# A change to a kernel

A Trainium2 kernel in raw Bass. Each change is traced through the code before it is run; then its result is given, and at the end why.

## The inputs

From the reference program:

~~~python
D_MODEL = 1024
BATCH = 1
SEQ = 128
DEPTH = 2
DEC_BATCH = 1
DEC_SEQ = 256
PAST_LEN = 128
GRID_W = 64
NA_W = D_MODEL // 4
NA_HEADS = 4
NA_DH = NA_W // NA_HEADS
NA_WIN_R = 8
NA_WIN_C = 16
DF_W = D_MODEL // 4
DF_HEADS = 4
DF_DV = DF_W // DF_HEADS
DF_DQK = DF_DV // 2
ML_W = D_MODEL // 2
ML_HEADS = 4
ML_DH = ML_W // ML_HEADS
ML_CHUNK = 128
MIX_W = NA_W + DF_W + ML_W
IN_COLS = 3 * NA_W + 2 * DF_HEADS * 2 * DF_DQK + DF_W + 4 * ML_W + 4 * ML_HEADS
N_EXPERTS = 32
TOP_K = 4
D_EXPERT = D_MODEL // 4
D_SHARED = D_EXPERT
ROUTED_SCALE = 2.5
ROPE_BASE = 10000.0
Q_BLOCK = 128
EPS = 1e-6
kernel_name = "hybrid_na_mlstm_diffattn_moe_dit_step"
F32 = jnp.float32
~~~

The reference program's inputs, by name, type and shape:

~~~text
x_prompt: float32 [1, 128, 1024]
x_sample: float32 [1, 256, 1024]
cache_na_k: float32 [1, 2, 4, 128, 64]
cache_na_v: float32 [1, 2, 4, 128, 64]
cache_df_k: float32 [1, 2, 4, 2, 128, 32]
cache_df_v: float32 [1, 2, 4, 128, 64]
state_ml_C: float32 [1, 2, 2, 4, 128, 128]
state_ml_n: float32 [1, 2, 2, 4, 128]
state_ml_m: float32 [1, 2, 2, 4]
c: float32 [1, 1024]
c_ctx: float32 [1024]
w_ada: float32 [2, 1024, 6144]
b_ada: float32 [2, 6144]
g_norm1: float32 [2, 1024]
g_norm2: float32 [2, 1024]
w_in: float32 [2, 1024, 3600]
w_out: float32 [2, 1024, 1024]
na_qn: float32 [2, 64]
na_kn: float32 [2, 64]
na_rpb: float32 [2, 4, 15, 31]
df_qn: float32 [2, 32]
df_kn: float32 [2, 32]
df_lam: float32 [2, 4, 32]
df_subln: float32 [2, 64]
ml_gate_b: float32 [2, 4, 4]
ml_outn: float32 [2, 128]
w_router: float32 [2, 1024, 32]
b_router: float32 [2, 32]
w_exp1: float32 [2, 32, 1024, 256]
w_exp3: float32 [2, 32, 1024, 256]
w_exp2: float32 [2, 32, 256, 1024]
w_sh1: float32 [2, 1024, 256]
w_sh3: float32 [2, 1024, 256]
w_sh2: float32 [2, 256, 1024]
~~~

## The kernel

This version passes the check below. Parts that the changes do not touch are left out, as marked.

~~~python
from contextlib import ExitStack
import concourse.bass as bass
import numpy as np
from concourse import mybir
F32 = mybir.dt.float32
F32R = mybir.dt.float32r
I32 = mybir.dt.int32
U32 = mybir.dt.uint32
HIGH_BITS = 0xFFFFF000
ALU = mybir.AluOpType
ACT = mybir.ActivationFunctionType
AX = mybir.AxisListType
P = 128
DEPTH, D = 2, 1024
DEPTH_RUN = DEPTH
KC = D // P
T = 3
GRID_W = 64
NAH, NAD = 4, 64
DFH, DFD, DFV = 4, 32, 64
# ... lines 21 to 23 left out
NE, TOPK, DE = 32, 4, 256
ROUTED_SCALE = 2.5
EPS = 1e-6
WIN_C = 16
RPB_R, RPB_C = 15, 31
NEG = -1e30
# ... lines 30 to 51 stand in the diff
        row = (t * P + p) // GRID_W
# ... lines 53 to 69 stand in the diff
def round_high(eng, out, in_):
    return eng.tensor_copy(hi(out), in_)
class Chain:
    def __init__(self, eng, sem, base=0):
        self.eng, self.sem, self.n, self.base = eng, sem, 0, base
    def __call__(self, ins):
        self.n += 1
        ins.then_inc(self.sem, 1)
        self.eng.wait_ge(self.sem, self.base + self.n)
        return ins
def program(nc, A, O, debug=None):
    with ExitStack() as top:
        top.enter_context(nc.allow_non_contiguous_dma(reason="a few short vectors are loaded across partitions"))
        def sb(name, shape, dt=F32, ctx=top):
            return ctx.enter_context(nc.sbuf_tensor(name, shape, dt))
# ... lines 85 to 89 left out
        def end_section():
            nc.all_engine_barrier()
# ... lines 92 to 98 stand in the diff
        gate = sb("gate", [P, 2, D])
        small = sb("small", [P, 256])
        npass = sb("npass", [P, 1], I32)
        nhalf = small[:, 0:8]
        ssq, rstd = small[:, 32:35], small[:, 36:39]
        PS = top.enter_context(nc.psum_tensor("PS", [P, 8, 512], F32))
        ident = cst[:, C_ID:C_ID + P]
        ones = cst[:, C_ONES:C_ONES + P]
        NRING = 12
        landed = [sem(f"slot_landed{i}") for i in range(NRING)]
        slot_used = sem("slot_used")
        loaded = sem("small_loaded")
# ... lines 111 to 116 left out
        N = {k: sem(k) for k in (
# ... lines 118 to 121 left out
            "att_tr", "att_ev", "sc_mm", "nm_ready", "ex_ready", "w_ready", "pt_mm", "pt_ev",
            "pv_mm", "pv_ev", "exin", "exout", "mix_df", "mqk_tr", "mqk_ev", "st_mm", "st_ev",
# ... lines 124 to 130 stand in the diff
        S = N
# ... lines 132 to 136 left out
        with ExitStack() as sec:
            ring = sb("ring0", [P, NRING, SLOTF], ctx=sec)
# ... lines 139 to 141 left out
            ccol = sb("ccol", [P, KC, 2], ctx=sec)
            mstage = sb("mstage", [P, 64], ctx=sec)
            NB = 12
# ... lines 145 to 151 stand in the diff
                    sp.dma_start(x[:, 1:3, :], A["x_sample"][0].rearrange("(t p) d -> p t d", p=P)).then_inc(loaded, 16)
                    n = 0
                    for l in range(DEPTH):
                        for b in range(NB):
                            for half in range(2):
                                if n >= NRING:
                                    sp.wait_ge(slot_used, n - NRING + 1)
                                src = A["w_ada"][l, half * 512:(half + 1) * 512, b * 512:(b + 1) * 512]
# ... lines 160 to 163 left out
                def _(pool):
                    pool.memset(nhalf, -0.5).then_inc(chain_p, 1)
                    for l in range(DEPTH):
                        for t in range(2):
                            for r2 in range(2):
                                for h in range(NAH):
                                    r = 2 * t + r2
                                    base = A["na_rpb"][l, h]
                                    src = bass.AP(tensor=base.tensor,
# ... lines 173 to 285 left out
        LATE = 2
# ... lines 287 to 292 stand in the diff
                attT = sb("attT", [P, 8, 512], ctx=sec)
# ... lines 294 to 306 left out
                R = sb("R", [4, T, 2, 2, P], ctx=sec)
# ... lines 308 to 345 left out
                def values_of(batch, m):
                    t, kind = batch
                    at, ck, h = (512, 1, m) if kind == "na" else (1280, 3, 2 * int(kind[2]) + m)
# ... lines 349 to 353 left out
                with nc.Block() as block:
                    @block.sync
                    def _(sp):
                        for at, n, name in ((B_NAG, 64, "na_qn"), (B_NAG + 64, 64, "na_kn"), (B_DFG, 32, "df_qn"),
                                            (B_DFG + 32, 32, "df_kn"), (B_SUB, 64, "df_subln"), (B_OUT, 128, "ml_outn"),
                                            (B_BR, 32, "b_router")):
                            sp.dma_start(prm[:, at:at + n], bcast(A[name][l], n)).then_inc(loaded, 16)
                        sp.dma_start(prm[:, B_GB:B_GB + 16], bcast(A["ml_gate_b"][l], 16)).then_inc(loaded, 16)
# ... lines 362 to 367 stand in the diff
                                sp.wait_ge(slot_used, n - NSA + 1)
                        sp.dma_start(ring[:, 0, 0:128].rearrange("p (c n) -> p c n", c=KC),
                                     A["w_in"][l, :, 3584:3600].rearrange("(c p) n -> p c n", p=P)).then_inc(landed[0], 16)
                        n = 1
                        for w, groups in (("w_in", 7), ("w_out", 2)):
                            for gr in range(groups):
                                for half in range(2):
                                    slot_free()
                                    src = A[w][l, half * 512:(half + 1) * 512, gr * 512:(gr + 1) * 512]
# ... lines 377 to 380 left out
                    def _(pool):
# ... lines 382 to 408 left out
                        for i in range(2):
                            pool.wait_ge(S["ms_ready"], 2 + i)
                            pool.tensor_tensor(ms2, ms2, nhalf[:, 0:1].to_broadcast([P, 12]), ALU.pow).then_inc(S["r_ready"], 1)
# ... lines 412 to 416 left out
                    @block.scalar
# ... lines 418 to 424 stand in the diff
                        act.activation(e1, e1, ACT.Ln, bias=ones[:, 0:1]).then_inc(S["exout"], 1)
                        def proj_evac(u, g, t):
                            act.wait_ge(S["proj_mm"], u + 1)
                            dst = {3: tok[:, t, 512:1024], 4: p[:, t, 1536:2048], 6: p[:, t, 2048:2560],
                                   5: vaug[:, t, :, 0:MLD]}.get(g)
                            if dst is None:
                                dst = p[:, t, g * 512:(g + 1) * 512]
                            src = PS[:, u % 2, :]
                            if g == 5:
                                src = src.rearrange("p (h d) -> p h d", h=4)
# ... lines 435 to 506 left out
                    def _(pe):
# ... lines 508 to 580 left out
                            def turn(j):
                                m = f + j
                                if m >= 2:
                                    pe.wait_ge(S["pt_ev"], m - 1)
                                if kind == "na":
                                    pe.wait_ge(S["ex_ready"], 4 * i + j + 1)
                                else:
                                    pe.wait_ge(S["w_ready"], 2 * sum(b[1] != "na" for b in BATCHES[:i]) + j + 1)
                                src = (W2 if kind == "na" else W1)[:, j, :]
                                for c in range(nc_):
                                    mm = pe.transpose(PS[:, 6 + m % 2, c * P:(c + 1) * P], src[:, c * P:(c + 1) * P], ident)
                                mm.then_inc(S["pt_mm"], 1)
# ... lines 593 to 628 left out
                        for t in range(T):
                            for j in range(2):
                                for h in range(MLH):
                                    src = tok[:, t, 512 + h * P:512 + (h + 1) * P] if j == 0 else p[:, t, 1536 + h * P:1536 + (h + 1) * P]
# ... lines 633 to 640 left out
                        def spread(i):
                            t, d = ML_ORDER[i]
# ... lines 643 to 649 stand in the diff
                        spread(0)
# ... lines 651 to 687 left out
                        for j in range(2):
                            for t in range(T):
# ... lines 690 to 692 left out
                                for half in range(2):
                                    s = (n + half) % NSA
                                    pe.wait_ge(landed[s], 16 * ((n + half) // NSA + 1))
                                    for c in range(4):
                                        k = half * 4 + c
                                        mm = pe.matmul(PS[:, 4 + o % 2, :], hT[:, k, t * P:(t + 1) * P],
                                                       ring[:, s, c * 512:(c + 1) * 512], start=(k == 0), stop=(k == 7))
                                mm.then_inc(S["out_mm"], 1)
                            n += 2
                    @block.vector
# ... lines 703 to 709 stand in the diff
                        dve.memset(vaug[:, :, :, MLD], 1.0).then_inc(chain_v, 1)
# ... lines 711 to 718 left out
                        dve.tensor_tensor(f, e2, e1, ALU.subtract).then_inc(S["lf_ready"], 1)
# ... lines 720 to 726 stand in the diff
                            v(dve.tensor_copy(R[:, t].rearrange("p d k n -> p (d k n)"), PS[0:4, 5 + t, :]))
# ... lines 728 to 742 left out
                        dve.tensor_tensor(diag, sm[0:4, 400:412, None].to_broadcast([4, 12, 4]),
                                          cst[0:4, None, C_ID:C_ID + 4].to_broadcast([4, 12, 4]), ALU.mult).then_inc(S["rows_v"], 1)
# ... lines 745 to 748 left out
                        v(dve.tensor_reduce(ms[:, 0:24], nq.rearrange("p (g d) -> p g d", d=NAD), AX.X, ALU.add))
                        v(dve.tensor_reduce(ms[:, 24:72], dq.rearrange("p (g d) -> p g d", d=DFD), AX.X, ALU.add))
                        v(dve.tensor_scalar(ms[:, 0:24], ms[:, 0:24], 1.0 / NAD, EPS, ALU.mult, ALU.add))
# ... lines 752 to 758 stand in the diff
                            v(dve.tensor_tensor(na, na, ms[:, 8 * t:8 * t + 8, None].to_broadcast([P, 8, NAD]), ALU.mult))
                            na = p[:, t, 0:512].rearrange("p (a h d) -> p a h d", a=2, h=4)
                            gn_ = prm[:, B_NAG:B_NAG + 128].rearrange("p (a d) -> p a d", a=2)
                            v(dve.tensor_tensor(na, na, gn_[:, :, None, :].to_broadcast([P, 2, 4, NAD]), ALU.mult))
                            df = p[:, t, 768:1280].rearrange("p (g d) -> p g d", d=DFD)
                            v(dve.tensor_tensor(df, df, ms[:, 24 + 16 * t:40 + 16 * t, None].to_broadcast([P, 16, DFD]), ALU.mult))
                            df = p[:, t, 768:1280].rearrange("p (a h d) -> p a h d", a=2, h=8)
                            gd = prm[:, B_DFG:B_DFG + 64].rearrange("p (a d) -> p a d", a=2)
                            ins = dve.tensor_tensor(df, df, gd[:, :, None, :].to_broadcast([P, 2, 8, DFD]), ALU.mult)
                            if t == 0:
# ... lines 769 to 782 stand in the diff
                        c3 = cols.rearrange("p q (n h) -> p q n h", h=4)
                        g3 = arg.rearrange("p q (n h) -> p q n h", h=4)
                        v(dve.scalar_tensor_tensor(arg[:, 0, :], cols[:, 2, :], -1.0, cols[:, 1, :], ALU.mult, ALU.subtract))
                        v(dve.tensor_tensor(g3[:, 1], mprev, c3[:, 1], ALU.subtract))
                        v(dve.tensor_tensor(g3[:, 2], c3[:, 0], mlast, ALU.subtract))
                        dve.tensor_tensor(g3[:, 3], mprev, mlast, ALU.subtract).then_inc(S["exin"], 1)
# ... lines 789 to 852 left out
                        for i, (t, d) in enumerate(ML_ORDER):
                            td = 2 * t + d
                            dve.wait_ge(S["mb_mm"], i + 1)
                            X = tmp[:, :, 0:P]
# ... lines 857 to 864 stand in the diff
                                dve.tensor_tensor(wk[:, :].rearrange("p (h n) -> p h n", h=4),
                                                  p[:, t, 1536:2048].rearrange("p (h n) -> p h n", h=4),
                                                  arg4(2, td)[:, :, None].to_broadcast([P, 4, P]), ALU.mult).then_inc(S["wk_ready"], 1)
                            dve.wait_ge(S["e_ready"], i + 1)
                            dve.wait_ge(S["st_ev"], T)
                            dve.tensor_tensor(num[:, :, 0:P], X, ST[:, t, :].rearrange("p (h n) -> p h n", h=4), ALU.mult).then_inc(S["s_ready"], 1)
# ... lines 871 to 934 left out
            with ExitStack() as layer:
# ... lines 936 to 938 left out
                posm = sb("posm", [P, T, NE + 2], ctx=layer)
                wts = sb("wts", [P, T, NE + 2], ctx=layer)
                with ExitStack() as sec:
# ... lines 942 to 1091 left out
                            dve.wait_ge(S["sh_done"], T)
# ... lines 1093 to 1105 stand in the diff
                    hidT = sb("hidTC", [P, 2, 2, P], ctx=sec)
# ... lines 1107 to 1201 stand in the diff
                                    return pe.matmul(out, hi(al), hi(wh), start=False, stop=last)
# ... lines 1203 to 1248 stand in the diff
                                            pe.wait_ge(S["sc_ev"], 6 * g + q)
# ... lines 1250 to 1328 stand in the diff
                        end_section()
# ... lines 1330 to 1367 left out
    A = {n[3:]: nc.dram_tensor(n, a.shape, mybir.dt.from_np(a.dtype), kind="ExternalInput").ap() for n, a in arrays.items()}
# ... lines 1369 to 1372 left out
~~~

## The check

Each version is built for the chip and then run in the instruction-level simulator with its race detector on. The run must end, and the outputs must be finite and agree with the reference within bounds. A version can fail by a data race, a semaphore race, a deadlock, NaN or inf, wrong values, a read of memory that it has not written, or a refusal by the build. The simulator fills memory that was never written with NaN and refuses most reads of bytes that still belong to an earlier tile. The race detector takes semaphore waits and drains, with what follows from them, as order. Queue order serves between TensorE's matmuls and transposes, except in the row-tile case below; on another engine it does not order a compute instruction's write after an earlier compute instruction's read, whatever the distance. It also counts as data races, when nothing orders them, two engines on one PSUM bank and 32-partition quadrant, reads included; two matmuls from different row tiles of one tiling mode into one bank and quadrant; and two Pool instructions in which different Q7 cores both read or both write the same 16 partitions, the cores being counted from each operand's start partition. A wait on an engine's compute instruction covers its earlier compute instructions. Most reads of SBUF or PSUM bytes last written under another tensor's name are refused, padding included.

## Change 1, to the kernel above

~~~diff
--- before.py
+++ after.py
@@ -30,22 +30,23 @@
 SLOTS = P
 GROUP = 4
 SLOTF = 2048
-C_ID, C_IOTA, C_TRIU, C_ONES, C_MF, C_MB = 0, 128, 256, 384, 512, 640
-C_COL, C_COS, C_SIN, C_LAM, C_SEL, C_SELC, C_N = 768, 832, 896, 960, 964, 1476, 1732
+C_ID, C_IOTA, C_TRIU, C_ONES, C_TAB = 0, 128, 256, 384, 512
+T_MF, T_MB, T_COL, T_COS, T_SIN, T_LAM, T_SEL, T_N = 0, 128, 256, 320, 384, 448, 452, 964
 B_NAG, B_DFG, B_SUB, B_OUT, B_GB, B_BR, B_LAM, B_N = 0, 128, 192, 256, 384, 400, 432, 560
 def constants():
-    c = np.zeros((P, C_N), np.float32)
+    c = np.zeros((P, C_TAB + T_N), np.float32)
+    tab = c[:, C_TAB:]
     p = np.arange(P)
     c[:, C_ID:C_ID + P] = np.eye(P)
     c[:, C_IOTA:C_IOTA + P] = p[None, :]
     c[:, C_TRIU:C_TRIU + P] = p[:, None] < p[None, :]
     c[:, C_ONES:C_ONES + P] = 1.0
-    c[:, C_MF:C_MF + P] = np.where(p[:, None] <= p[None, :], 0.0, 1e30)
-    c[:, C_MB:C_MB + P] = np.where(p[:, None] >= p[None, :], 0.0, 1e30)
+    tab[:, T_MF:T_MF + P] = np.where(p[:, None] <= p[None, :], 0.0, 1e30)
+    tab[:, T_MB:T_MB + P] = np.where(p[:, None] >= p[None, :], 0.0, 1e30)
     col = p % GRID_W
     first = np.clip(col - WIN_C // 2, 0, GRID_W - WIN_C)
     k = np.arange(GRID_W)
-    c[:, C_COL:C_COL + GRID_W] = np.where((k >= first[:, None]) & (k < first[:, None] + WIN_C), 0.0, NEG)
+    tab[:, T_COL:T_COL + GRID_W] = np.where((k >= first[:, None]) & (k < first[:, None] + WIN_C), 0.0, NEG)
     nf = DFD // 4
     inv = 1.0 / (10000.0 ** (np.arange(nf, dtype=np.float32) / nf))
     for t in range(2):
@@ -53,17 +54,15 @@
         for a, pos in enumerate((row, col)):
             ang = pos.astype(np.float32)[:, None] * inv
             at = t * DFD + a * 2 * nf
-            c[:, C_COS + at:C_COS + at + nf] = c[:, C_COS + at + nf:C_COS + at + 2 * nf] = np.cos(ang)
-            c[:, C_SIN + at:C_SIN + at + nf] = -np.sin(ang)
-            c[:, C_SIN + at + nf:C_SIN + at + 2 * nf] = np.sin(ang)
+            tab[:, T_COS + at:T_COS + at + nf] = tab[:, T_COS + at + nf:T_COS + at + 2 * nf] = np.cos(ang)
+            tab[:, T_SIN + at:T_SIN + at + nf] = -np.sin(ang)
+            tab[:, T_SIN + at + nf:T_SIN + at + 2 * nf] = np.sin(ang)
     for layer in range(DEPTH):
         lam_init = 0.8 - 0.6 * np.exp(-0.3 * layer)
-        c[:, C_LAM + 2 * layer] = lam_init
-        c[:, C_LAM + 2 * layer + 1] = 1.0 - lam_init
+        tab[:, T_LAM + 2 * layer] = lam_init
+        tab[:, T_LAM + 2 * layer + 1] = 1.0 - lam_init
     for h in range(MLH):
-        c[h, C_SEL + h * P:C_SEL + (h + 1) * P] = 1.0
-    for i in range(2):
-        c[i, C_SELC + i * P:C_SELC + (i + 1) * P] = 1.0
+        tab[h, T_SEL + h * P:T_SEL + (h + 1) * P] = 1.0
     return c
 def hi(ap):
     return ap.bitcast(F32R)
@@ -92,7 +91,7 @@
             nc.gpsimd.dma_reset(range(sems[0].num, sems[-1].num + 1))
             nc.gpsimd.sem_clear(range(sems[0].num, sems[-1].num + 1))
             nc.all_engine_barrier()
-        cst = sb("cst", [P, C_N])
+        cst = sb("cst", [P, C_TAB])
         x = sb("x", [P, T, D])
         prm = sb("prm", [P, B_N])
         mcol = sb("mcol", [P, 64])
@@ -124,7 +123,7 @@
             "mb_mm", "mb_free", "d_ready", "e_ready", "s_ready", "wk_ready", "num_mm", "num_ev", "upd_mm",
             "c_ready", "ml_done", "sig_e", "mix_ready", "mix_tr", "mix_ev", "out_mm", "x_done",
             "rt_mm", "rt_e", "rt_s", "mask_ready", "pos_mm", "back_tr", "back_ev", "total_mm", "route_done",
-            "cut_v", "cut_p", "low_v", "low_p", "he_ev", "ga_mm", "gs_mm", "gs_ev", "pb_ready", "silu", "hid_ready",
+            "cut_v", "cut_p", "cut_s", "low_v", "low_p", "ga_mm", "ga_ev", "gs_ev", "pb_ready", "silu", "hid_ready",
             "ht_mm", "ht_ev", "hidT_low", "y_high", "y_low", "sc_ev",
             "sh_mm", "sh_silu", "sh_hid", "sh_tr", "sh_trev", "sh_down", "sh_done",
         )}
@@ -145,7 +144,7 @@
             with nc.Block() as block:
                 @block.sync
                 def _(sp):
-                    sp.dma_start(cst[:, :], A["consts"]).then_inc(loaded, 16)
+                    sp.dma_start(cst[:, :], A["consts"][:, 0:C_TAB]).then_inc(loaded, 16)
                     sp.dma_start(ccol[:, :, 0], A["c_ctx"].rearrange("(c p) -> p c", p=P)).then_inc(loaded, 16)
                     sp.dma_start(ccol[:, :, 1], A["c"][0].rearrange("(c p) -> p c", p=P)).then_inc(loaded, 16)
                     sp.dma_start(x[:, 0, :], A["x_prompt"][0]).then_inc(loaded, 16)
@@ -287,6 +286,7 @@
         with nc.Fori(0, DEPTH_RUN) as l:
             with ExitStack() as sec:
                 tok = sb("tokA", [P, T, D], ctx=sec)
+                tab = sb("tab", [P, T_N], ctx=sec)
                 ring = sb("ringA", [P, NSA, SLOTF], ctx=sec)
                 hT = sb("hT", [P, KC, T * P], ctx=sec)
                 p = sb("p", [P, T, 2560], ctx=sec)
@@ -362,6 +362,7 @@
                         sp.dma_start(prm[:, B_LAM:B_LAM + 128], bcast(A["df_lam"][l], 128)).then_inc(loaded, 16)
                         sp.dma_start(mcol[:, :], mcold[l]).then_inc(loaded, 16)
                         sp.dma_start(m0, A["state_ml_m"][0, l].rearrange("r h -> h r")).then_inc(loaded, 16)
+                        sp.dma_start(tab[:, :], A["consts"][:, C_TAB:C_TAB + T_N]).then_inc(loaded, 16)
                         n = 0
                         def slot_free():
                             if n >= NSA:
@@ -418,7 +419,7 @@
                     def _(act):
                         a = Chain(act, chain_s)
                         norm_act(act, 0)
-                        act.wait_ge(loaded, 16 * 11)
+                        act.wait_ge(loaded, 16 * 12)
                         norm_ev_act(act, 0, hT)
                         act.wait_ge(S["exin"], 1)
                         a(act.activation(e1, e1, ACT.Exp, scale=-1.0))
@@ -643,7 +644,7 @@
                             if i >= 2:
                                 pe.wait_ge(S["mb_free"], i - 1)
                             for h in range(MLH):
-                                mm = pe.matmul(PS[:, 3 + i % 2, h * P:(h + 1) * P], cst[0:4, C_SEL + h * P:C_SEL + (h + 1) * P],
+                                mm = pe.matmul(PS[:, 3 + i % 2, h * P:(h + 1) * P], tab[0:4, T_SEL + h * P:T_SEL + (h + 1) * P],
                                                R[:, t, d, 1, :], start=True, stop=True)
                             mm.then_inc(S["mb_mm"], 1)
                         pe.wait_ge(S["st_ev"], T)
@@ -703,7 +704,7 @@
                     def _(dve):
                         v = Chain(dve, chain_v)
                         norm_dve(dve)
-                        dve.wait_ge(loaded, 16 * 11)
+                        dve.wait_ge(loaded, 16 * 12)
                         norm_ev_dve(dve, 0, hT)
                         dve.memset(zrow, 0.0).then_inc(chain_v, 1)
                         v.n += 1
@@ -720,7 +721,7 @@
                         lam = prm[:, B_LAM:B_LAM + 128].rearrange("p (a b d) -> p a b d", a=2, b=2)
                         v(dve.tensor_tensor(lam[:, :, 0, :], lam[:, :, 0, :], lam[:, :, 1, :], ALU.mult))
                         v(dve.tensor_reduce(lamt[:, 0:2], lam[:, :, 0, :], AX.X, ALU.add))
-                        v(dve.tensor_copy(small[:, 102:104], cst[:, bass.ds(C_LAM + 2 * l, 2)]))
+                        v(dve.tensor_copy(small[:, 102:104], tab[:, bass.ds(T_LAM + 2 * l, 2)]))
                         v(dve.tensor_scalar(prm[:, B_SUB:B_SUB + 64], prm[:, B_SUB:B_SUB + 64], small[:, 103:104], None, ALU.mult))
                         for t in range(T):
                             dve.wait_ge(S["rows_tr"], t + 1)
@@ -752,7 +753,7 @@
                         dve.tensor_scalar(ms[:, 24:72], ms[:, 24:72], 1.0 / DFD, EPS, ALU.mult, ALU.add).then_inc(S["ms_ready"], 1)
                         bv = bias[:, :, :, :].rearrange("p t h (j k) -> p (t h j) k", k=64)
                         dve.wait_ge(loaded2, 16 * 10)
-                        v(dve.tensor_tensor(bv, bv, cst[:, None, C_COL:C_COL + 64].to_broadcast([P, 32, 64]), ALU.add))
+                        v(dve.tensor_tensor(bv, bv, tab[:, None, T_COL:T_COL + 64].to_broadcast([P, 32, 64]), ALU.add))
                         dve.wait_ge(S["r_ready"], 1)
                         for t in range(T):
                             na = p[:, t, 0:512].rearrange("p (g d) -> p g d", d=NAD)
@@ -769,14 +770,14 @@
                                 ins.then_inc(S["qk_ready"], 1)
                                 continue
                             v(ins)
-                            co, si = C_COS + (t - 1) * DFD, C_SIN + (t - 1) * DFD
+                            co, si = T_COS + (t - 1) * DFD, T_SIN + (t - 1) * DFD
                             xr = p[:, t, 768:1280].rearrange("p (g r s f) -> p g r s f", r=2, s=2, f=8)
                             yr = wkr = tmp.rearrange("p a b -> p (a b)")[:, 0:512].rearrange("p (g r s f) -> p g r s f", r=2, s=2, f=8)
                             for s_ in range(2):
-                                sn = cst[:, si:si + DFD].rearrange("p (r s f) -> p r s f", r=2, s=2)[:, None, :, s_, :]
+                                sn = tab[:, si:si + DFD].rearrange("p (r s f) -> p r s f", r=2, s=2)[:, None, :, s_, :]
                                 v(dve.tensor_tensor(yr[:, :, :, s_, :], xr[:, :, :, 1 - s_, :], sn.to_broadcast([P, 16, 2, 8]), ALU.mult))
                             df = p[:, t, 768:1280].rearrange("p (g d) -> p g d", d=DFD)
-                            v(dve.tensor_tensor(df, df, cst[:, None, co:co + DFD].to_broadcast([P, 16, DFD]), ALU.mult))
+                            v(dve.tensor_tensor(df, df, tab[:, None, co:co + DFD].to_broadcast([P, 16, DFD]), ALU.mult))
                             dve.tensor_tensor(p[:, t, 768:1280], p[:, t, 768:1280], tmp.rearrange("p a b -> p (a b)")[:, 0:512],
                                               ALU.add).then_inc(S["qk_ready"], 1)
                         mprev, mlast = bcs[:, :, 0, :], bcs[:, :, 1, :]
@@ -857,8 +858,8 @@
                             v(dve.tensor_tensor(X, PS[:, 3 + i % 2, :].rearrange("p (h n) -> p h n", h=4),
                                                 col4(0, td)[:, :, None].to_broadcast([P, 4, P]), ALU.subtract))
                             dve.sem_inc(S["mb_free"], 1)
-                            mask = C_MF if d == 0 else C_MB
-                            dve.tensor_tensor(X, X, cst[:, None, mask:mask + P].to_broadcast([P, 4, P]), ALU.max).then_inc(S["d_ready"], 1)
+                            mask = T_MF if d == 0 else T_MB
+                            dve.tensor_tensor(X, X, tab[:, None, mask:mask + P].to_broadcast([P, 4, P]), ALU.max).then_inc(S["d_ready"], 1)
                             if i < 4:
                                 if i:
                                     dve.wait_ge(S["upd_mm"], i)
@@ -1093,13 +1094,12 @@
                     end_section()
                 passes = nc.values_load(npass[0:1, 0:1], min_val=1, max_val=T)
                 with ExitStack() as sec:
-                    NR = 4
-                    ring = sb("ringC", [P, NR, SLOTF], ctx=sec)
+                    raw = sb("raw", [P, 3, SLOTF], ctx=sec)
                     high = sb("high", [P, 3, SLOTF], ctx=sec)
                     low = sb("low", [P, 3, SLOTF], ctx=sec)
-                    Pb = sb("Pb", [P, 2, T, SLOTS], ctx=sec)
+                    Pb = sb("Pb", [P, 2, T, 2 * SLOTS], ctx=sec)
                     PTb = sb("PTb", [P, GROUP, T * P], ctx=sec)
-                    hTe = sb("hTe", [P, 2, KC, SLOTS], ctx=sec)
+                    hTe = sb("hTe", [P, 12, 2, 2 * SLOTS], ctx=sec)
                     gs = sb("gs", [P, 2], ctx=sec)
                     sg = sb("sgC", [P, DE], ctx=sec)
                     hid = sb("hidC", [P, DE], ctx=sec)
@@ -1107,95 +1107,115 @@
                     yh = sb("yh", [P, GROUP, D], ctx=sec)
                     yl = sb("yl", [P, GROUP, D], ctx=sec)
                     NG = NE // GROUP
-                    GS = 3 * GROUP
+                    LOADS = (32, 32, 16)
+                    CV, CP = 3, 1
                     wcol = lambda c: bass.ds(c, 1)
-                    CV, CP = 3, 1
-                    loads = lambda s: 16 * sum(2 if i % 3 < 2 else 1 for i in range(s % NR, s + 1, NR))
-                    loads_group = lambda s: loads(s % NR + GS - NR)
-                    def cut_done(eng, g, s):
-                        e, k = GROUP * g + s // 3, s % 3
+                    def block_of(pair, k):
+                        return 4 * (pair % 2) + k if k < 4 else 4 + k
+                    def cut_done(eng, e, k):
                         if k == 1:
                             eng.wait_ge(S["low_p"], e + 1 + CP)
                         else:
                             eng.wait_ge(S["low_v"], 2 * e + (1 if k == 0 else 2) + CV)
+                    def products_done(eng, e, k):
+                        eng.wait_ge(slot_used, 3 * e + k + 4)
                     with nc.Fori(0, passes) as _pass:
                         with nc.Block() as block:
                             @block.sync
                             def _(sp):
                                 with sp.Fori(0, NG) as g:
                                     for j in range(GROUP):
+                                        e = GROUP * g + j
                                         for k in range(3):
-                                            s = 3 * j + k
-                                            r = s % NR
-                                            cut_done(sp, g, s - NR)
-                                            e = GROUP * g + j
+                                            cut_done(sp, e - 1, k)
                                             if k < 2:
                                                 rows = slice(k * 512, (k + 1) * 512)
-                                                dst = ring[:, r, :].rearrange("p (c w n) -> p c w n", c=4, w=2)
+                                                dst = raw[:, k, :].rearrange("p (c w n) -> p c w n", c=4, w=2)
                                                 for w in range(2):
                                                     sp.dma_start(dst[:, :, w, :], A[("w_exp1", "w_exp3")[w]][l, e, rows, :]
-                                                                 .rearrange("(c p) n -> p c n", p=P)).then_inc(landed[r], 16)
+                                                                 .rearrange("(c p) n -> p c n", p=P)).then_inc(landed[k], 16)
                                             else:
-                                                sp.dma_start(ring[:, r, :].rearrange("p (c n) -> p c n", c=2),
-                                                             A["w_exp2"][l, e].rearrange("(c p) n -> p c n", p=P)).then_inc(landed[r], 16)
+                                                sp.dma_start(raw[:, k, :].rearrange("p (c n) -> p c n", c=2),
+                                                             A["w_exp2"][l, e].rearrange("(c p) n -> p c n", p=P)).then_inc(landed[k], 16)
                             @block.gpsimd
                             def _(pool):
-                                def rest(e, s):
+                                def rest(e):
                                     pool.wait_ge(S["cut_p"], e + 1)
-                                    pool.tensor_tensor(hi(low[:, 1, :]), ring[:, s % NR, :], high[:, 1, :], ALU.subtract).then_inc(S["low_p"], 1)
-                                def step(g, last=False):
-                                    for j in range(GROUP):
-                                        e = GROUP * g + j
-                                        if not (last and j == GROUP - 1):
-                                            rest(e + 1, 3 * j + 4)
+                                    pool.tensor_tensor(hi(low[:, 1, :]), raw[:, 1, :], high[:, 1, :], ALU.subtract).then_inc(S["low_p"], 1)
                                 pool.sem_inc(S["low_p"], CP)
-                                rest(0, 1)
-                                with pool.Fori(0, NG - 1) as g:
-                                    step(g)
-                                step(NG - 1, last=True)
+                                with pool.Fori(0, NE) as e:
+                                    rest(e)
                             @block.scalar
                             def _(act):
-                                def take(quad, n):
-                                    act.wait_ge(S["ga_mm"], n)
-                                    for part in range(2):
-                                        act.activation(hi(hTe[:, part, 4 * quad:4 * quad + 4, :].rearrange("p c n -> p (c n)")),
-                                                       PS[:, part, :], ACT.Copy).then_inc(S["he_ev"], 1)
+                                def take(pair, k, n):
+                                    act.wait_ge(S["ga_mm"], n + 1)
+                                    act.activation(hi(hTe[:, block_of(pair, k)].rearrange("p a n -> p (a n)")), PS[:, k % 2, :],
+                                                   ACT.Copy).then_inc(S["ga_ev"], 1)
+                                def turned(j, n):
+                                    act.wait_ge(S["pt_mm"], n)
+                                    act.activation(gs[:, j % 2:j % 2 + 1], PS[:, 4, 384:385], ACT.Copy).then_inc(S["gs_ev"], 1)
+                                    act.activation(hi(PTb[:, j, :]), PS[:, 4, 0:T * P], ACT.Copy).then_inc(S["pt_ev"], 1)
+                                def cut_down(e):
+                                    act.wait_ge(landed[2], LOADS[2] * (e + 1))
+                                    products_done(act, e - 1, 2)
+                                    act.activation(hi(high[:, 2, :]), raw[:, 2, :], ACT.Copy).then_inc(S["cut_s"], 1)
                                 def step(g, last=False):
                                     for j in range(GROUP):
                                         e = GROUP * g + j
                                         more = not (last and j == GROUP - 1)
-                                        act.wait_ge(slot_used, 3 * e + 5)
+                                        pair = j // 2 + 1
+                                        k0 = 4 * (j % 2)
+                                        gathering = not (last and pair == 2)
+                                        products_done(act, e, 1)
                                         act.activation(sg[:, :], PS[:, 2, 0:DE], ACT.Silu).then_inc(S["silu"], 1)
-                                        if more:
-                                            take(0, 2 * e + 3)
+                                        if gathering:
+                                            take(pair, k0, 16 * g + 8 * pair + k0)
+                                        if j < GROUP - 1:
+                                            turned(j + 1, e + 2)
                                         act.wait_ge(S["ht_mm"], e + 1)
                                         act.activation(hi(hidT[:, 0, :, :].rearrange("p b n -> p (b n)")), PS[:, 3, 0:DE], ACT.Copy).then_inc(S["ht_ev"], 1)
-                                        act.wait_ge(S["pt_mm"], e + 1)
-                                        act.activation(hi(PTb[:, j, :]), PS[:, 4, 0:T * P], ACT.Copy).then_inc(S["pt_ev"], 1)
-                                        act.wait_ge(slot_used, 3 * e + 6)
+                                        if gathering:
+                                            take(pair, k0 + 1, 16 * g + 8 * pair + k0 + 1)
+                                            take(pair, k0 + 2, 16 * g + 8 * pair + k0 + 2)
+                                        products_done(act, e, 2)
                                         act.activation(hi(yh[:, j, :].rearrange("p (b n) -> p b n", b=2)), PS[:, 5:7, :], ACT.Copy).then_inc(S["y_high"], 1)
+                                        if gathering:
+                                            take(pair, k0 + 3, 16 * g + 8 * pair + k0 + 3)
                                         if more:
-                                            take(1, 2 * e + 4)
-                                take(0, 1)
-                                take(1, 2)
+                                            cut_down(e + 1)
+                                        if more and j == GROUP - 1:
+                                            act.wait_ge(S["sc_mm"], 6 * g + 6)
+                                            turned(0, e + 2)
+                                act.wait_ge(landed[2], LOADS[2])
+                                act.activation(hi(high[:, 2, :]), raw[:, 2, :], ACT.Copy).then_inc(S["cut_s"], 1)
+                                for k in range(KC):
+                                    take(0, k, k)
+                                turned(0, 1)
                                 with act.Fori(0, NG - 1) as g:
                                     step(g)
                                 step(NG - 1, last=True)
                             @block.tensor
                             def _(pe):
                                 pe.sem_inc(slot_used, 3)
-                                def gather(quad, b):
+                                def gather(pair, k, n):
+                                    if isinstance(n, int) and n < 2:
+                                        pass
+                                    else:
+                                        pe.wait_ge(S["ga_ev"], n - 1)
                                     for part, src in enumerate((tokh, tokl)):
-                                        for kk in range(4):
-                                            k = 4 * quad + kk
-                                            for c in range(T):
-                                                mm = pe.matmul(PS[:, part, kk * P:(kk + 1) * P], hi(src[:, c, k * P:(k + 1) * P]),
-                                                               hi(Pb[:, b, c, :]), start=(c == 0), stop=(c == T - 1))
+                                        for c in range(T):
+                                            mm = pe.matmul(PS[:, k % 2, part * 256:(part + 1) * 256], hi(src[:, c, k * P:(k + 1) * P]),
+                                                           hi(Pb[:, pair % 2, c, :]), start=(c == 0), stop=(c == T - 1))
                                     mm.then_inc(S["ga_mm"], 1)
-                                def slot_weights(b, e):
+                                def turn(j, e):
+                                    pe.wait_ge(S["pt_ev"], e + 1)
+                                    pe.wait_ge(S["gs_ev"], e + 1)
+                                    at = slice((j % 2) * SLOTS, (j % 2 + 1) * SLOTS)
                                     for c in range(T):
-                                        mm = pe.matmul(PS[:, 7, 0:1], Pb[:, b, c, :], wts[:, c, wcol(e)], start=(c == 0), stop=(c == T - 1))
-                                    mm.then_inc(S["gs_mm"], 1)
+                                        pe.matmul(PS[:, 4, 384:385], Pb[:, j // 2, c, at], wts[:, c, wcol(e)], start=(c == 0), stop=(c == T - 1))
+                                    for c in range(T):
+                                        mm = pe.transpose(PS[:, 4, c * P:(c + 1) * P], Pb[:, j // 2, c, at], ident)
+                                    mm.then_inc(S["pt_mm"], 1)
                                 def three(out, ah, al, wh, wl, first, last):
                                     pe.matmul(out, hi(ah), hi(wh), start=first, stop=False)
                                     pe.matmul(out, hi(ah), hi(wl), start=False, stop=False)
@@ -1203,46 +1223,46 @@
                                 def step(g, last=False):
                                     for j in range(GROUP):
                                         e = GROUP * g + j
-                                        b = j % 2
-                                        more = not (last and j == GROUP - 1)
+                                        own = j // 2
+                                        pair, k0 = own + 1, 4 * (j % 2)
+                                        gathering = not (last and pair == 2)
+                                        n0 = 16 * g + 8 * pair + k0
+                                        at = slice((j % 2) * SLOTS, (j % 2 + 1) * SLOTS)
                                         for half in range(2):
-                                            pe.wait_ge(S["he_ev"], 4 * e + 2 + 2 * half)
-                                            cut_done(pe, g, 3 * j + half)
+                                            pe.wait_ge(S["ga_ev"], 16 * g + 8 * own + 4 * half + 4)
+                                            cut_done(pe, e, half)
                                             for c in range(4):
                                                 k = 4 * half + c
                                                 w = slice(c * 512, (c + 1) * 512)
-                                                mm = three(PS[:, 2, :], hTe[:, 0, k, :], hTe[:, 1, k, :], high[:, half, w],
-                                                           low[:, half, w], k == 0, k == 7)
+                                                h = hTe[:, block_of(own, k)]
+                                                mm = three(PS[:, 2, :], h[:, 0, at], h[:, 1, at], high[:, half, w], low[:, half, w], k == 0, k == 7)
                                             mm.then_inc(slot_used, 1)
-                                        if more:
-                                            pe.wait_ge(S["pb_ready"], e + 2)
-                                            gather(0, 1 - b)
-                                            if j == 0:
-                                                pe.wait_ge(S["sc_ev"], 6 * g + 1)
-                                            pe.wait_ge(S["gs_ev"], e + 1)
-                                            slot_weights(1 - b, e + 1)
+                                        if gathering:
+                                            if j % 2 == 0:
+                                                pe.wait_ge(S["pb_ready"], 2 * g + pair + 1)
+                                            gather(pair, k0, n0)
+                                        if j < GROUP - 1:
+                                            turn(j + 1, e + 1)
                                         pe.wait_ge(S["hid_ready"], e + 1)
+                                        if j == 0:
+                                            pe.wait_ge(S["sc_ev"], 6 * g + 1)
                                         for f in range(2):
                                             mm = pe.transpose(PS[:, 3, f * P:(f + 1) * P], hid[:, f * P:(f + 1) * P], ident)
                                         mm.then_inc(S["ht_mm"], 1)
-                                        pe.wait_ge(S["pt_ev"], e + 1)
-                                        for c in range(T):
-                                            mm = pe.transpose(PS[:, 4, c * P:(c + 1) * P], Pb[:, b, c, :], ident)
-                                        mm.then_inc(S["pt_mm"], 1)
+                                        if gathering:
+                                            gather(pair, k0 + 1, n0 + 1)
+                                            gather(pair, k0 + 2, n0 + 2)
                                         pe.wait_ge(S["hidT_low"], e + 1)
                                         pe.wait_ge(S["y_low"], e + 1)
-                                        cut_done(pe, g, 3 * j + 2)
+                                        cut_done(pe, e, 2)
                                         for half in range(2):
                                             for f in range(2):
                                                 w = slice(f * D + half * 512, f * D + (half + 1) * 512)
                                                 mm = three(PS[:, 5 + half, :], hidT[:, 0, f, :], hidT[:, 1, f, :],
                                                            high[:, 2, w], low[:, 2, w], f == 0, f == 1)
                                         mm.then_inc(slot_used, 1)
-                                        if more:
-                                            pe.wait_ge(S["he_ev"], 4 * e + 6)
-                                            gather(1, 1 - b)
-                                    if not last:
-                                        pe.wait_ge(S["gs_ev"], GROUP * g + GROUP + 1)
+                                        if gathering:
+                                            gather(pair, k0 + 3, n0 + 3)
                                     for q in range(2 * T):
                                         c, half = q // 2, q % 2
                                         if q >= 2:
@@ -1250,79 +1270,83 @@
                                         for j in range(GROUP):
                                             if q == 0:
                                                 pe.wait_ge(S["y_low"], GROUP * g + j + 2)
+                                                if j == GROUP - 1:
+                                                    pe.wait_ge(S["pt_ev"], GROUP * g + GROUP + 1)
                                             for yy in (yh, yl):
                                                 mm = pe.matmul(PS[:, (7, 3)[q % 2], :], hi(PTb[:, j, c * P:(c + 1) * P]),
                                                                hi(yy[:, j, half * 512:(half + 1) * 512]),
                                                                start=(j == 0 and yy is yh), stop=(j == GROUP - 1 and yy is yl))
                                         mm.then_inc(S["sc_mm"], 1)
+                                    if not last:
+                                        turn(0, GROUP * g + GROUP)
                                 pe.wait_ge(S["pb_ready"], 1)
-                                gather(0, 0)
-                                pe.wait_ge(S["he_ev"], 2)
-                                gather(1, 0)
-                                slot_weights(0, 0)
+                                for k in range(KC):
+                                    gather(0, k, k)
+                                turn(0, 0)
                                 with pe.Fori(0, NG - 1) as g:
                                     step(g)
                                 step(NG - 1, last=True)
                             @block.vector
                             def _(dve):
-                                for name in ("pt_ev", "y_low", "sc_ev"):
+                                for name in ("pt_ev", "gs_ev", "y_low", "sc_ev"):
                                     dve.sem_inc(S[name], 1)
                                 dve.sem_inc(S["low_v"], CV)
-                                def one_hot(b, e):
+                                def one_hots(b, e):
                                     for c in range(T):
-                                        ins = dve.tensor_scalar(hi(Pb[:, b, c, :]), cst[:, C_IOTA:C_IOTA + P], posm[:, c, wcol(e)], None, ALU.is_equal)
+                                        for i in range(2):
+                                            ins = dve.tensor_scalar(hi(Pb[:, b, c, i * SLOTS:(i + 1) * SLOTS]), cst[:, C_IOTA:C_IOTA + P],
+                                                                    posm[:, c, wcol(e + i)], None, ALU.is_equal)
                                     ins.then_inc(S["pb_ready"], 1)
-                                def weights(b, n):
-                                    dve.wait_ge(S["gs_mm"], n)
-                                    dve.tensor_copy(gs[:, b:b + 1], PS[:, 7, 0:1]).then_inc(S["gs_ev"], 1)
-                                def cut(g, s):
-                                    r, k = s % NR, s % 3
-                                    dve.wait_ge(landed[r], loads_group(s) * g + loads(s))
-                                    dve.wait_ge(slot_used, GS * g + s + 1)
-                                    round_high(dve, high[:, k, :], ring[:, r, :]).then_inc(S["cut_p" if k == 1 else "cut_v"], 1)
-                                    if k != 1:
-                                        dve.wait_ge(S["cut_v"], 2 * GROUP * g + 2 * (s // 3) + (1 if k == 0 else 2))
-                                        dve.tensor_tensor(hi(low[:, k, :]), ring[:, r, :], high[:, k, :], ALU.subtract).then_inc(S["low_v"], 1)
+                                def cut_high(e, k, first=False):
+                                    dve.wait_ge(landed[k], LOADS[k] * (e + 1))
+                                    if not first:
+                                        products_done(dve, e - 1, k)
+                                    round_high(dve, high[:, k, :], raw[:, k, :]).then_inc(S["cut_p" if k else "cut_v"], 1)
+                                def cut_low(e, k):
+                                    dve.wait_ge(S["cut_s" if k else "cut_v"], e + 1)
+                                    dve.tensor_tensor(hi(low[:, k, :]), raw[:, k, :], high[:, k, :], ALU.subtract).then_inc(S["low_v"], 1)
                                 def step(g, last=False):
                                     for j in range(GROUP):
                                         e = GROUP * g + j
                                         b = j % 2
                                         more = not (last and j == GROUP - 1)
-                                        if more:
-                                            cut(g, 3 * j + 3)
                                         dve.wait_ge(S["silu"], e + 1)
-                                        dve.wait_ge(S["gs_ev"], e + 1)
+                                        dve.wait_ge(S["gs_ev"], e + 2)
                                         dve.scalar_tensor_tensor(hid[:, :], PS[:, 2, DE:2 * DE], gs[:, b:b + 1], sg[:, :],
                                                                  ALU.mult, ALU.mult).then_inc(S["hid_ready"], 1)
                                         if more:
-                                            weights(1 - b, e + 2)
+                                            cut_high(e + 1, 1)
                                         dve.wait_ge(S["ht_ev"], e + 1)
                                         dve.tensor_tensor(hi(hidT[:, 1, :, :].rearrange("p b n -> p (b n)")), PS[:, 3, 0:DE],
                                                           hidT[:, 0, :, :].rearrange("p b n -> p (b n)"), ALU.subtract).then_inc(S["hidT_low"], 1)
                                         if more:
-                                            cut(g, 3 * j + 4)
+                                            cut_high(e + 1, 0)
+                                            cut_low(e + 1, 0)
+                                        if j % 2 and not last:
                                             dve.wait_ge(S["pt_mm"], e + 1)
-                                            one_hot(b, e + 2)
+                                            one_hots(j // 2, e + 3)
                                         dve.wait_ge(S["y_high"], e + 1)
                                         dve.tensor_tensor(hi(yl[:, j, :].rearrange("p (b n) -> p b n", b=2)), PS[:, 5:7, :],
                                                           yh[:, j, :].rearrange("p (b n) -> p b n", b=2), ALU.subtract).then_inc(S["y_low"], 1)
-                                        if more:
-                                            cut(g, 3 * j + 5)
+                                        if j < GROUP - 1:
+                                            cut_low(e + 1, 2)
                                     for q in range(2 * T):
                                         c, half = q // 2, q % 2
                                         dve.wait_ge(S["sc_mm"], 6 * g + q + 1)
                                         at = acc[:, c, half * 512:(half + 1) * 512]
                                         dve.tensor_tensor(at, at, PS[:, (7, 3)[q % 2], :], ALU.add).then_inc(S["sc_ev"], 1)
-                                one_hot(0, 0)
-                                one_hot(1, 1)
-                                cut(0, 0)
-                                cut(0, 1)
-                                cut(0, 2)
-                                weights(0, 1)
+                                    if not last:
+                                        cut_low(GROUP * g + GROUP, 2)
+                                one_hots(0, 0)
+                                one_hots(1, 2)
+                                for k in range(2):
+                                    cut_high(0, k, first=True)
+                                cut_low(0, 0)
+                                cut_low(0, 2)
                                 with dve.Fori(0, NG - 1) as g:
                                     step(g)
                                 step(NG - 1, last=True)
-                                dve.wait_ge(S["pb_ready"], NE + 1)
+                                dve.wait_ge(S["pb_ready"], NE // 2)
                                 dve.tensor_scalar(posm[:, :, 0:NE], posm[:, :, 0:NE], -float(SLOTS), None, ALU.add).then_inc(chain_v, 1)
                                 dve.wait_ge(chain_v, 1)
                                 dve.wait_ge(S["sc_ev"], 6 * NG + 1)
~~~

### Trace

1. Hunks, in order.
- Constants: `cst` shrinks from 1732 to 512 columns; masks, rope, lambda and selectors move to `tab` (964 columns). `C_SELC` goes.
- Semaphores: `he_ev`, `gs_mm` out; `cut_s`, `ga_ev` in.
- Setup DMA takes `[:, 0:C_TAB]`.
- Layer section: new `tab`, one more DMA on `loaded`, waits 11→12, readers renamed on PE and DVE.
- Expert buffers: `ring` (4 slots) becomes `raw` (3); `Pb` doubles; `hTe` becomes 12 blocks of 512.
- Expert streams: loads, Pool rest, ACT takes/turns/down cut, PE paired gather and `turn`, DVE one-hots and cuts, final `pb_ready` count.

2. `tab`. Offsets: LAM 448..452, SEL 452 + 4*128 = 964 = T_N; DRAM width 512 + 964, matching the DMA slice. DMAs on `loaded`: 7 norm/router vectors, `ml_gate_b`, `df_lam`, `mcol`, `m0` = 11, plus `tab` = 12. ACT and DVE wait for 192, the full sum, so no partial count is taken there. Pool's lines are left out. PE reads `tab[0:4, T_SEL...]` beside `R`, which DVE writes after its 192 wait; PE's wait for `R` is left out, but any order on `R` covers `tab`. Closed as far as printed.

3. Does the expert section fit? Bytes per partition: raw, high, low 3*24576 = 73728; Pb 6144; PTb 6144; hTe 12*512*4 = 24576; gs 8; sg and hid 2048; hidT 2048; yh, yl 32768. Sum 147464. Outer printed: cst 2048, x 12288, prm 2240, mcol 256, gate 8192, small 1024, npass 4, posm and wts 816, in all 26868. `tokh`, `tokl`, `acc` are allocated in left-out lines; at [P, 3, 1024] each they add 36864. Total 211196. The Trainium skill's SBUF page gives about 208 KiB usable, leaving about 1,600. Growth over the old section is -8192 + 3072 + 16384 - 4880 = +6384. Alignment padding and unseen small tensors could matter; the printed sum fits. Some risk remains.

4. Raw loads. Sync waits `cut_done(sp, e - 1, k)`. `low_v` starts at 3: k=0 needs 2e+2, k=2 needs 2e+3, and `low_p` (starts at 1) needs e+1. At e=0 these are 2, 3, 1, met. DVE's order of low cuts is (0,0),(0,2),(1,0),(1,2)..., so after (e-1,0) `low_v` is 2e+2, after (e-1,2) 2e+3. Each low cut follows the high cut of its slot through `cut_v`, `cut_p` or `cut_s`, so both readers of `raw` have finished. `landed[k]` grows 32, 32, 16 per expert and the next expert's DMA starts only after the cut; no later DMA can fill a wait.

5. `high`/`low` reuse. Products set `slot_used` to 3e+4, 3e+5, 3e+6 from a start of 3; `products_done(e,k)` asks 3e+k+4. `cut_high(e+1,k)` and ACT `cut_down(e+1)` wait for it. Pool writes `low[1]` after `cut_p`, DVE writes `low[2]` after `cut_s`, both later than those waits. PE's `cut_done(pe,e,2)` asks 2e+5, which is low (e,2), and ACT's high precedes it through `cut_s`. An ACT copy into an F32R view is legal in kind: `yh` is produced that way, and the residue is taken from the rounded value.

6. Gather indices. The prologue makes n = 0..7; in group 0, j=0 gives n0 = 8, j=1 12, j=2 16, j=3 20; group 1 j=0 gives 24. No gap. Bank is k%2 = n%2, and the wait `ga_ev >= n - 1` means gather n-2 was copied. In one bank, part 0's group ends before part 1's `start`; the PSUM page says that clears bits, not data, so part 0's values stay readable.

7. Can `hTe` be overwritten early? Blocks for k<4 are 4*(pair%2)+k; for k≥4 blocks 8..11 are single. The single ones are rewritten at odd j, after ACT's `products_done(act, e, 1)`: both products of the pair's second expert have finished. At j=2 pair 2 writes blocks 0..3, last read by j=1, also behind that wait. PE for own pair waits `16g + 8*own + 4*half + 4`: own 0, group 0 gives 4 and 8, exactly the prologue; own 1 gives 12 and 16. Closed.

8. One-hots. The prologue makes pairs 0 and 1 (`pb_ready` 2). At j=1 buffer 0 gets experts 4g+4, 4g+5 after `pt_mm >= 4g+2`, the turn of j=1; PE's earlier reads are covered. At j=3 buffer 1 gets 4g+6, 4g+7 after the turn of j=3, while PE's gathers use buffer 0. PE needs 2g+2 at j=0 and 2g+3 at j=2, both reached. Total 2 + 7*2 = 16 = `NE // 2`; the last columns are 30 and 31. The posm update is thus behind its last reads.

9. Bank 4 and `gs`. `turn(j+1, e+1)` waits `pt_ev` and `gs_ev` ≥ e+2: one seed plus e+1 copies. ACT reads after `pt_mm`. The transposes write columns 0..383, leaving column 384's value. DVE asks `gs_ev >= e+2`, which is expert e's weight. ACT rewrites a `gs` column two experts later; PE waited on the intervening `hid_ready` before the products ACT waited for. The seed is DVE's and later counts ACT's, but ACT cannot add before PE passes the seed wait, so no wait has two possible fillers.

10. Scatter. PE at q=0 needs `y_low` 4g+j+2 and for j=3 `pt_ev` 4g+5; PTb 0..2 were covered by `turn(3)`, which waited 4g+4. Bank 7's previous reader is covered by `sc_ev >= 6g+1`, now before the bank 3 transposes at j=0, which also covers q=5. PTb[0] is rewritten after `sc_mm >= 6g+6`; yh and yl follow the same count.

11. Is there a cycle? At j=3 ACT runs y_high, take, `cut_down(e+1)`, then waits for the scatters. Its load needs `low_v` 2e+5, made by `cut_low(e,2)` in the step j=2. The scatters need DVE's yl and adds; DVE reaches `cut_low(4g+4,2)` after them, with ACT's `cut_s` already free to come. PE then turns, needing `pt_ev` and `gs_ev` 4g+5, already present. Within j, PE's gathers k0, k0+1, k0+2, k0+3 meet ACT's takes in the same order, and k0+2 needs only take k0. In the last group pair 2 and the final turn are skipped on all engines alike, by `gathering` and `j < GROUP - 1`. No cycle.

12. Remaining PSUM pairs: bank 2 is ACT, then DVE after `silu`, then PE after `hid_ready`; bank 3 is ACT, then DVE after `ht_ev`, then PE after `hidT_low`; banks 5 and 6 go by `y_high`, then `y_low`. No unordered pair.

13. Weighing. No counted wait or reuse fails. The riskiest new access is ACT's rewrite of single blocks 8..11, closed by `products_done(act, e, 1)`. What remains doubtful is the space margin and left-out users of removed names. Forecast: a pass.

Verdict before the run: it passes the check (chance of passing: 83 in 100).

### Result

The version passed the check.

## Why change 1 passed

A near version failed with a data race:

~~~text
PsumBankConflict: PSUM bank conflict (core 0): Activation READ(PS) and the earlier DVE READ(PS) both use PSUM bank 4, partitions 0-31, and nothing orders them: the earlier instruction is DVE instruction #375 and engine Activation is only synchronized with DVE instructions through #364.
Prior Instruction I-4332 : DVE TensorCopy wait:S[pt_mm]>=1 out=[dt.float32@gs_set:[[2, 128], [1, 1]]] in=[dt.float32@PS_set+2432:[[4096, 128], [1, 1]]]  update:S[gs_ev]++1
Current Instruction I-3144 : ACT Activation wait:S[pt_mm]>=1 out=[dt.float32r@PTb_set:[[1536, 128], [1, 384]]] in=[dt.float32@PS_set+2048:[[4096, 128], [1, 384]], 0, 1, 0] func=ActivationFunctionType.Copy  update:S[pt_ev]++1
~~~

From that version to this one:

~~~diff
--- before.py
+++ after.py
@@ -1154,4 +1154,5 @@
                                 def turned(j, n):
                                     act.wait_ge(S["pt_mm"], n)
+                                    act.activation(gs[:, j % 2:j % 2 + 1], PS[:, 4, 384:385], ACT.Copy).then_inc(S["gs_ev"], 1)
                                     act.activation(hi(PTb[:, j, :]), PS[:, 4, 0:T * P], ACT.Copy).then_inc(S["pt_ev"], 1)
                                 def cut_down(e):
@@ -1297,7 +1298,4 @@
                                                                     posm[:, c, wcol(e + i)], None, ALU.is_equal)
                                     ins.then_inc(S["pb_ready"], 1)
-                                def weights(b, n):
-                                    dve.wait_ge(S["pt_mm"], n)
-                                    dve.tensor_copy(gs[:, b:b + 1], PS[:, 4, 384:385]).then_inc(S["gs_ev"], 1)
                                 def cut_high(e, k, first=False):
                                     dve.wait_ge(landed[k], LOADS[k] * (e + 1))
@@ -1325,6 +1323,4 @@
                                             cut_high(e + 1, 0)
                                             cut_low(e + 1, 0)
-                                        if j < GROUP - 1:
-                                            weights(1 - b, e + 2)
                                         if j % 2 and not last:
                                             dve.wait_ge(S["pt_mm"], e + 1)
@@ -1342,5 +1338,4 @@
                                     if not last:
                                         cut_low(GROUP * g + GROUP, 2)
-                                        weights(0, GROUP * g + GROUP + 1)
                                 one_hots(0, 0)
                                 one_hots(1, 2)
@@ -1349,5 +1344,4 @@
                                 cut_low(0, 0)
                                 cut_low(0, 2)
-                                weights(0, 1)
                                 with dve.Fori(0, NG - 1) as g:
                                     step(g)
~~~

The easiest place to break was bank 4. The old kernel kept the slot weight in bank 7, where DVE's `weights` read `PS[:, 7, 0:1]`, while ACT copied the transposes out of bank 4. Now `turn` puts both in bank 4: the weight at `PS[:, 4, 384:385]`, the transposes in columns 0 to 383, under one `pt_mm` increment.

In the near version's prologue DVE read the weight and ACT the transposes, each after `pt_mm` alone. The message names the pair: DVE I-4332 reads `PS_set+2432` (4*512 + 384) and ACT I-3144 reads `PS_set+2048` (4*512), both waiting `S[pt_mm]>=1`. Nothing orders them, and disjoint columns do not help.

The rule is in the check (two engines on one bank and quadrant, reads included), in the message, and on the Trainium skill's PSUM page, which measured ScalarE reads against VectorE reads as collisions.

The passing version moves the weight copy into `turned`, so ACT does both reads. For the weight, DVE now reads only `gs` in SBUF, after `gs_ev` reaches e + 2. PE waits for `pt_ev` and `gs_ev` before it writes bank 4 again.

On a chip. No chip run of this version is shown, and a pass in the simulator leaves that open.

The trace in hindsight. The forecast was right. Step 9 decided it in part: it has ACT read bank 4 and PE wait on both `pt_ev` and `gs_ev`, but it never says that a DVE read of column 384 would collide. Step 13 calls the `hTe` blocks riskiest; the near run broke at bank 4.

One false statement, in step 11: "the final turn are skipped on all engines alike, by `gathering` and `j < GROUP - 1`". The turn of slot 0 is skipped on PE by `if not last:` and on ACT by `more and j == GROUP - 1`.

Steps 2 and 3 rested on left-out lines: PE's wait for `R`, and the shapes of `tokh`, `tokl` and `acc`. The pass settles the space doubt.

To carry over. When two results are packed into one PSUM bank and 32-partition quadrant under one semaphore, check which engine reads each: two engines released by the same count collide there even on disjoint columns, so give both reads to one engine or order them.
